# A change to a kernel

A Trainium2 kernel in raw Bass. Each change is traced through the code before it is run; then its result is given, and at the end why.

## The inputs

From the reference program:

~~~python
D_MODEL = 1024
BATCH = 1
SEQ = 512
DEPTH = 2
DEC_BATCH = 8
DEC_SEQ = 16
PAST_LEN = 128
CHUNK = 64
N_EVEN = (DEPTH + 1) // 2
N_ODD = DEPTH // 2
N_HEADS = 8
N_KV_HEADS = 2
Q_PER_KV = N_HEADS // N_KV_HEADS
HEAD_DIM = 64
ATTN_WIDTH = N_HEADS * HEAD_DIM
KV_WIDTH = N_KV_HEADS * HEAD_DIM
WINDOW = 128
WINDOW_CHUNKS = WINDOW // CHUNK
N_BUCKETS = 32
MAX_DISTANCE = 128
CONV_WIDTH = D_MODEL // 2
CONV_K = 3
IN_WIDTH = ATTN_WIDTH + 2 * KV_WIDTH + 3 * CONV_WIDTH
MIX_WIDTH = ATTN_WIDTH + CONV_WIDTH
SPLIT_POINTS = (ATTN_WIDTH, ATTN_WIDTH + KV_WIDTH, ATTN_WIDTH + 2 * KV_WIDTH,
                ATTN_WIDTH + 2 * KV_WIDTH + CONV_WIDTH, ATTN_WIDTH + 2 * KV_WIDTH + 2 * CONV_WIDTH)
POOL_SIZES = (2, 4, 8, 16)
POOL_GROUPS = len(POOL_SIZES)
POOL_GROUP = D_MODEL // POOL_GROUPS
POOL_MAX = max(POOL_SIZES)
D_FF = 2816
EPS = 1e-6
NEG = -1e30
kernel_name = "hybrid_streaming_encoder_step"
_drawn_inputs = setup_inputs
def setup_inputs(seed: int = 0) -> dict:
    key = jax.random.key(seed)
    ks = jax.random.split(key, 20)
    f32 = jnp.float32
    def nrm(k, shape, s):
        return s * jax.random.normal(k, shape, f32)
    lc = min(WINDOW, PAST_LEN)
    return {
        "x_prompt": nrm(ks[0], (BATCH, SEQ, D_MODEL), 1.0),
        "x_sample": nrm(ks[1], (DEC_BATCH, DEC_SEQ, D_MODEL), 1.0),
        "cache_attn_k": nrm(ks[2], (N_EVEN, DEC_BATCH, lc, N_KV_HEADS, HEAD_DIM), 1.0),
        "cache_attn_v": nrm(ks[3], (N_EVEN, DEC_BATCH, lc, N_KV_HEADS, HEAD_DIM), 1.0),
        "cache_conv": nrm(ks[4], (N_EVEN, DEC_BATCH, CONV_K - 1, CONV_WIDTH), 1.0),
        "cache_pool": nrm(ks[5], (N_ODD, DEC_BATCH, POOL_MAX - 1, D_MODEL), 1.0),
        "norm_g": 1.0 + nrm(ks[6], (DEPTH, 3, D_MODEL), 0.05),
        "ffn_w_gate": nrm(ks[7], (DEPTH, 2, D_MODEL, D_FF), D_MODEL ** -0.5),
        "ffn_w_up": nrm(ks[8], (DEPTH, 2, D_MODEL, D_FF), D_MODEL ** -0.5),
        "ffn_w_down": nrm(ks[9], (DEPTH, 2, D_FF, D_MODEL), D_FF ** -0.5),
        "mix_w_in": nrm(ks[10], (N_EVEN, D_MODEL, IN_WIDTH), D_MODEL ** -0.5),
        "mix_w_out": nrm(ks[11], (N_EVEN, MIX_WIDTH, D_MODEL), MIX_WIDTH ** -0.5),
        "conv_w": nrm(ks[12], (N_EVEN, CONV_K, CONV_WIDTH), CONV_K ** -0.5),
        "attn_sinks": nrm(ks[13], (N_EVEN, N_HEADS), 0.5),
        "rel_bias_table": nrm(ks[14], (N_BUCKETS, N_HEADS), 0.5),
        "pool_w": nrm(ks[15], (N_ODD, POOL_GROUPS, POOL_GROUP, POOL_GROUP), POOL_GROUP ** -0.5),
        "pool_scale": 1.0 + nrm(ks[16], (N_ODD, D_MODEL), 0.1),
        "final_norm_g": 1.0 + nrm(ks[17], (D_MODEL,), 0.05),
    }
def setup_inputs(seed=0):
    import zlib
    import numpy as np
    out = dict(_drawn_inputs(seed))
    spreads = {}
    factors = {'attn_sinks': 35.656, 'rel_bias_table': 2.917}
    for name, (base, spread) in spreads.items():
        noise = np.random.default_rng([zlib.crc32(name.encode()), seed]).standard_normal(out[name].shape)
        drawn = base * np.exp(spread * noise) if base else spread * noise
        out[name] = __import__('jax').numpy.asarray(drawn.astype(out[name].dtype))
    for name, factor in factors.items():
        out[name] = (out[name] * factor).astype(out[name].dtype)
    return out
~~~

## The kernel

This version passes the check below. Parts that the changes do not touch are left out, as marked.

~~~python
from contextlib import ExitStack
import numpy as np
import concourse.bass as bass
from concourse import mybir
F32 = mybir.dt.float32
F32R = mybir.dt.float32r
ACT = mybir.ActivationFunctionType
ALU = mybir.AluOpType
AX = mybir.AxisListType
P = 128
D_MODEL, D_FF = 1024, 2816
SEQ, STREAMS, T_NEW = 512, 8, 16
TOKENS = SEQ + STREAMS * T_NEW
HALF = TOKENS // 2
# ... lines 15 to 17 left out
PLAIN = GROUPS[0]
# ... lines 19 to 23 left out
CHUNK, WINDOW, HD = 64, 128, 64
NCHUNK = SEQ // CHUNK
# ... lines 26 to 29 left out
HIST = 15
# ... lines 31 to 38 left out
OUT_CHUNK = {"ffn0": 0, "mix": 32, "ffn1": 40, "ffn2": 72, "ffn3": 104}
OUT_LANDED = {"ffn0": (0, 16), "mix": (256, 48), "ffn1": (448, 16), "ffn2": (704, 16), "ffn3": (960, 16)}
FFN_INDEX = {"ffn0": 0, "ffn1": 1, "ffn2": 2, "ffn3": 3}
NORM = {"ffn0": 0, "mix": 1, "ffn1": 2, "ffn2": 3, "pool": 4, "ffn3": 5, "end": 6}
SPLIT_NORM = {0: 0, 1: 1, 2: 2, 3: 3, 5: 4}
ROWS_NORM = {4: 0, 6: 1}
FFN_PHASE = ("ffn0", "ffn1", "ffn2", "ffn3")
AFTER = {"ffn0": "mix", "mix": "ffn1", "ffn1": "ffn2", "ffn2": "pool", "pool": "ffn3", "ffn3": "end"}
V_REST, V_SCALE, V_CONV, V_ROWS = 48, 56, 64, 76
# ... lines 48 to 53 left out
ROW_TURNS = [(0, 0, P), (1, 0, P), (2, 0, P // 2), (2, P // 2, P), (3, 0, P), (4, 0, P)]
# ... lines 55 to 63 left out
def wait(eng, sem, value):
    if not isinstance(value, int) or value > 0:
        eng.wait_ge(sem, value)
# ... lines 67 to 79 left out
def pooling_bands():
    out = np.zeros((P, 2 * len(POOL_SIZES), BAND), np.float32)
    r, c = np.arange(P)[:, None], np.arange(P)[None, :]
    for i, w in enumerate(POOL_SIZES):
        near = (c - r >= 0) & (c - r < w)
        own, first = near / w - (r == c), near / np.minimum(c + 1, w) - (r == c)
        for at, matrix in ((0, own), (P + 16, first)):
# ... lines 87 to 91 left out
def build(nc, ins, outs):
    (x_prompt, x_sample, cache_k, cache_v, cache_conv, cache_pool, norm_g, w_gate, w_up, w_down, w_in, w_out,
     conv_w, sinks, bias_table, pool_w, pool_scale, final_g) = ins
    (y_prompt, y_sample, new_k_p, new_v_p, new_conv_p, new_pool_p, new_k_s, new_v_s, new_conv_s, new_pool_s) = outs
# ... lines 96 to 98 left out
    with ExitStack() as stack:
# ... lines 100 to 102 left out
        def over(name, shape, at, dt=F32):
            return nc.alloc_sbuf_tensor_at(name, shape, dt, offset=at)
# ... lines 105 to 122 left out
        arena = -(-nc.sbuf_base // 32) * 32
        A_HI, A_LO = arena + 24832, arena + 24832 + 20480
        OUT_HI = arena + 68352 + 2560
# ... lines 126 to 133 left out
        sums = over("sums", [P, 3, 4 * P], arena + 30720)
# ... lines 135 to 144 left out
        mix_f = [over(f"mix_f{i}", [P, 4, HALF], arena + 10240 * i + 5120) for i in range(3)]
        b11_f = over("b11_f", [P, 4, HALF], HID_LO + 4 * 2560)
        b22_f = over("b22_f", [P, 4, HALF], HID_HI + 4 * 2560)
        b21_f = over("b21_f", [P, 4, HALF], arena + 30720)
        b12_f = over("b12_f", [P, 4, HALF], arena + 20480)
# ... lines 150 to 156 stand in the diff
        probs = over("probs", [P, 2, 2, WINDOW + CHUNK + 1], arena + 16384)
        probs_t0 = over("probs_t0", [P, 2, 2, P], arena + 19488)
        probs_t1 = over("probs_t1", [P, 2, P], arena + 21536)
        probs_late = over("probs_late", [P, 2, 2, CHUNK], arena + 22560)
        bias_s = over("bias_s", [P, PAST + T_NEW], arena + 23584)
        u_tail = over("u_tail", [P, CONV_T, 18], arena + 24160)
        conv_hist = over("conv_hist", [P, CONV_T, 2 * STREAMS], arena + 24448)
        q_t = over("q_t", [P, 4 * TOKENS], OUT_HI)
        k_t = over("k_t", [P, TOKENS], OUT_HI + 10240)
# ... lines 166 to 188 left out
        psum = keep(nc.psum_tensor("psum", [P, 8, 512], F32))
        def sem(name):
            return keep(nc.semaphore(name))
# ... lines 192 to 200 left out
        out_hi_done, out_split = sem("out_hi_done"), sem("out_split")
# ... lines 202 to 214 left out
        kv_turned, kv_copied = sem("kv_turned"), sem("kv_copied")
# ... lines 216 to 219 left out
        tail_turned, tail_copied = sem("tail_turned"), sem("tail_copied")
        scores_mm, scores_biased, max_done, exp_done = sem("scores_mm"), sem("scores_biased"), sem("max_done"), sem("exp_done")
# ... lines 222 to 227 stand in the diff
        band_mm, band_hi, band_lo = sem("band_mm"), sem("band_hi"), sem("band_lo")
        xg_done, row_sums_mm, row_rms_done, row_rstd_done = sem("xg_done"), sem("row_sums_mm"), sem("row_rms_done"), sem("row_rstd_done")
        rows_turned, rows_left, rows_right = sem("rows_turned"), sem("rows_left"), sem("rows_right")
        kv_stored, conv_stored, rows_stored = sem("kv_stored"), sem("conv_stored"), sem("rows_stored")
        def cols(half, lo=0, hi=HALF):
            return slice(half * HALF + lo, half * HALF + hi)
# ... lines 234 to 241 left out
        def row_stats(part):
            return [(slice(0, P), slice(0, 2)), (slice(0, 64), slice(2, 3))] if part == 0 else [(slice(0, P), slice(2, 5))]
        def sums_bank(r, part):
            return 0 if (r, part) == (0, 1) else 6
        def sq(i):
# ... lines 247 to 254 stand in the diff
                r = slice(64 * kv, 64 * kv + 64)
                dst = a[r, 0:4, SEQ + s * T_NEW:SEQ + (s + 2) * T_NEW].rearrange("p j (s t) -> p s j t", s=2)
                src = psum[r, 7, 256:512].rearrange("p (s n) -> p s n", s=2)[:, :, 64 * kv:64 * kv + 64]
                views.append((dst, src.rearrange("p s (j t) -> p s j t", j=4)))
            return views
# ... lines 260 to 292 left out
        def _(sp):
# ... lines 294 to 299 left out
            def load_ffn_out(phase, layer, which, group, d):
                k0, k1 = sum(GROUPS[:group]), sum(GROUPS[:group + 1])
                wait(sp, out_split, OUT_CHUNK[phase] + 8 * group + d - 1)
                src = w_down[layer, which].rearrange("(k p) c -> p k c", p=P)[:, k0:k1, d * P:d * P + P]
                sp.dma_start(out_raw[:, d % 2, 0:k1 - k0], src).then_inc(out_landed[d % 2], 16)
            wi = w_in[0].rearrange("(k p) c -> p k c", p=P)
            def load_mix_in(c):
                n = IN_CHUNK["mix"] + c
                slot = n % 2
                in_free(sp, n)
                kind, j = MIX_CHUNKS[c]
                if kind == "q":
                    for g in range(2):
                        for t in range(2):
                            at = g * 256 + (2 * j + t) * 64
                            sp.dma_start(in_raw[:, slot, t, :, g * 64:g * 64 + 64], wi[:, :, at:at + 64]).then_inc(in_landed[slot], 16)
                    return
                at = {"kv": (512, 640), "conv": (1280 + 128 * j, 1792 + 128 * j), "gate": (768 + 256 * j, 896 + 256 * j)}[kind]
                for t in range(2):
                    sp.dma_start(in_raw[:, slot, t], wi[:, :, at[t]:at[t] + P]).then_inc(in_landed[slot], 16)
            def load_mix_out(d):
                slot = d % 2
                wait(sp, out_split, OUT_CHUNK["mix"] + d - 1)
                c = slice(d * P, d * P + P)
                for g in range(2):
                    sp.dma_start(out_raw[g * 64:g * 64 + 64, slot, 0:4],
                                 w_out[0, g * 256:g * 256 + 256, c].rearrange("(k p) c -> p k c", p=64)).then_inc(out_landed[slot], 16)
                sp.dma_start(out_raw[:, slot, 4:8],
                             w_out[0, 512:1024, c].rearrange("(k p) c -> p k c", p=P)).then_inc(out_landed[slot], 16)
            def load_pool():
                n = IN_CHUNK["pool"]
                in_free(sp, n)
                for t in range(2):
                    src = pool_w[0, 2 * t:2 * t + 2].rearrange("g (k p) c -> p (g k) c", p=P)
                    dst = in_raw[:, n % 2, t].rearrange("p (q m) c -> p q (m c)", m=2)
                    sp.dma_start(dst, src).then_inc(in_landed[n % 2], 16)
            def load_ffn(phase, layer, which, next_in, next_out):
                for g in range(4):
                    f0 = sum(GROUPS[:g]) + 2
                    for f in range(f0, f0 + GROUPS[g] - 2 * (g == 3)):
                        load_ffn_in(phase, layer, which, f)
                    if g == 3:
                        next_in()
                    for d in range(2, 8):
                        load_ffn_out(phase, layer, which, g, d)
                    if g < 3:
                        load_ffn_out(phase, layer, which, g + 1, 0)
                        load_ffn_out(phase, layer, which, g + 1, 1)
                    else:
                        next_out()
# ... lines 350 to 358 left out
            def load_x(tile, rows, columns, piece):
                rows, columns = slice(*rows), slice(*columns)
                src = x_prompt[0, tile * P:(tile + 1) * P] if tile < 4 else x_sample.rearrange("s t d -> (s t) d")
                sp.dma_start(x_nat[rows, tile, columns], src[rows, columns]).then_inc(start_landed[piece], 16)
            for piece, columns in enumerate(((0, 512), (512, 1024))):
                for tile, hi in ((0, P), (1, P), (2, 64)):
                    load_x(tile, (0, hi), columns, piece)
            load_ffn_in("ffn0", 0, 0, 1)
# ... lines 367 to 375 stand in the diff
            start_ffn_out("ffn1", 0, 1)
            load_ffn("ffn1", 0, 1, lambda: start_ffn_in("ffn2", 1, 0), lambda: start_ffn_out("ffn2", 1, 0))
            load_ffn("ffn2", 1, 0, pool_then_ffn3, lambda: start_ffn_out("ffn3", 1, 1))
            load_ffn_in("ffn3", 1, 1, 1)
            load_ffn("ffn3", 1, 1, lambda: None, lambda: None)
            for tile in range(5):
                turns = 6 + (1, 2, 4, 5, 6)[tile]
                sp.wait_ge(rows_left, turns)
                sp.wait_ge(rows_right, turns)
                dst = y_prompt[0, tile * P:(tile + 1) * P] if tile < 4 else y_sample.rearrange("s t d -> (s t) d")
                sp.dma_start(dst, y_nat[:, tile]).then_inc(stored, 16)
            sp.wait_ge(stored, 16 * 5)
            sp.wait_ge(conv_stored, 16 * 2)
            sp.wait_ge(kv_stored, 16 * 4)
            sp.wait_ge(rows_stored, 16 * 9)
        @block.tensor
        def _(pe):
            def product(dst, w_hi, w_lo, v_hi, v_lo, first, last):
                pe.matmul(dst, w_hi, v_hi, start=first, stop=False)
                pe.matmul(dst, w_hi, v_lo, start=False, stop=False)
                return pe.matmul(dst, w_lo, v_hi, start=False, stop=last)
# ... lines 397 to 399 left out
            def start_factor(part):
                pe.wait_ge(factors_done, part + 1)
                at = 0
# ... lines 403 to 429 left out
            def turn_x(i):
                half, d = i // 8, i % 8
                wait(pe, xg_lo_done, i - (3 if i < KT else 1))
                at = 0
# ... lines 434 to 448 left out
            def between_first(q):
                def between(t, k):
                    if q == 1:
                        if (t, k) == (0, 1):
                            pe.wait_ge(start_landed[2], 16 * 3)
                        if (t, k) == (0, 0):
                            pe.wait_ge(vec_landed, 16 * 3)
                            pe.wait_ge(vec_ready, 1)
                            rest = V_ROWS - V_REST
                            pe.transpose(psum[:, 7, V_REST:V_ROWS], rest_nat[:, :], ident[0:rest, 0:rest]).then_inc(vec_turned, 1)
# ... lines 459 to 486 left out
            def out_unit(c, d, group_k, v, half, weights, moving, before_k=lambda k: None, banks=2):
                wait(pe, out_split, c + 1)
# ... lines 489 to 494 left out
            def part(bank, slot, b):
                hi, lo, _ = block_parts[b]
# ... lines 497 to 513 left out
            def ffn(phase, index):
# ... lines 515 to 529 left out
                for g, gk in enumerate(GROUPS):
# ... lines 531 to 534 left out
                    rows = ROWS_NORM.get(NORM[after]) if g == 3 else None
# ... lines 536 to 567 left out
            def scores(t):
                wait(pe, scores_biased, t)
                if t == 0:
                    pe.wait_ge(in_read, IN_UNIT["mix"] + 4)
                if t == 4:
                    pe.wait_ge(in_read, IN_UNIT["mix"] + 6)
# ... lines 574 to 581 left out
                else:
                    for i in range(2):
                        s = 2 * (t - NCHUNK) + i
                        new = slice(SEQ + T_NEW * s, SEQ + T_NEW * (s + 1))
                        for kv in range(2):
                            r = slice(64 * kv, 64 * kv + 64)
                            q = q_t[r, 4 * SEQ + 64 * s:4 * SEQ + 64 * (s + 1)]
                            pe.matmul(psum[r, 4, 192 * i:192 * i + PAST], q, ck_t[r, s, :], start=True, stop=True)
                            last = pe.matmul(psum[r, 4, 192 * i + PAST:192 * i + PAST + T_NEW], q, k_t[r, new],
                                             start=True, stop=True)
                last.then_inc(scores_mm, 1)
            def blocks(t):
                n = min(t + 1, 3) * CHUNK if t < NCHUNK else PAST + T_NEW
                return [(0, min(n, P))] + ([(P, n - P)] if n > P else [])
# ... lines 596 to 601 stand in the diff
                        keys = slice(1 + k0, 1 + k0 + nk)
                        if t < NCHUNK and b == 0:
                            for kv in range(2):
                                at = (2 * kv + pair) * P
                                last = pe.transpose(psum[0:nk, 6, at:at + P], probs[:, kv, pair, keys], ident[:, :])
                        elif t < NCHUNK:
                            last = pe.transpose(psum[:, 7, pair * P:pair * P + P], probs_late[:, pair].rearrange("p v k -> p (v k)"), ident[:, :])
                        else:
# ... lines 610 to 634 stand in the diff
                    values(i - 2)
            def attention_step(i):
                if 0 <= i - 1 < ATTN_UNITS:
# ... lines 638 to 640 left out
            for step, (c, half) in enumerate(MIX_UNITS):
                n = IN_CHUNK["mix"] + c
# ... lines 643 to 647 left out
                if step == 2:
                    pe.wait_ge(in_read, IN_UNIT["mix"] + 2)
                    pe.wait_ge(rstd_done, 4)
                    for c8 in range(NCHUNK):
                        w = P if c8 < NCHUNK - 1 else CHUNK
                        last = pe.transpose(psum[0:w, 6 + c8 // 4, (c8 % 4) * P:(c8 % 4 + 1) * P],
                                            v_t[:, c8 * CHUNK:c8 * CHUNK + w], ident[:, :])
                    last.then_inc(kv_turned, 1)
                    for i, src in enumerate((k_t[:, SEQ - P:SEQ], k_t[:, SEQ:], v_t[:, SEQ:])):
                        last = pe.transpose(psum[:, 4, i * P:(i + 1) * P], src, ident[:, :])
# ... lines 658 to 663 stand in the diff
                    last.then_inc(vs_turned, 1)
                    pe.wait_ge(cache_landed, 16 * 3)
                    for j in range(CONV_T):
                        last = pe.transpose(psum[:, 4, j * 16:(j + 1) * 16], cconv_nat[:, j * P:(j + 1) * P], ident[0:16, 0:16])
                    last.then_inc(cconv_turned, 1)
                if step == 4:
# ... lines 670 to 692 left out
            def band(i):
# ... lines 694 to 705 left out
                dst = psum[:, 4 + (i + 2) % 4]
                c = slice(d * P, d * P + P)
                own, first = (bands[:, 2 * g, HALF + at:HALF + at + P + HIST] for at in (0, P + 16))
# ... lines 709 to 745 left out
        def _(act):
# ... lines 747 to 755 left out
            def rows_out(r, i):
                tile, lo, hi = ROW_TURNS[i]
                act.wait_ge(rows_turned, 6 * r + i + 1)
                act.wait_ge(row_rstd_done, 2 * (r + 1) + (1 if i < 3 else 2))
                act.activation((h_rows, y_nat)[r][lo:hi, tile, 0:512], psum[lo:hi, 2 * rows_pair(r, i)], ACT.Copy,
                               scale=row_rstd[lo:hi, tile:tile + 1]).then_inc(rows_left, 1)
            def square(i, tile, lo, hi, b):
                columns = slice(0, D_MODEL) if b is None else slice(512 * b, 512 * b + 512)
                wait(act, squared, i - 1)
                act.activation(squares[lo:hi, i % 2, columns], x_nat[lo:hi, tile, columns], ACT.Square,
                               accum_out=sq_sums[lo:hi, b or 0, tile:tile + 1]).then_inc(squared, 1)
# ... lines 767 to 774 left out
            def first_hi(t, b):
                act.activation(in_hi[:, 0, t, 4 * b:4 * b + 4], in_raw[:, 0, t, 4 * b:4 * b + 4], ACT.Copy).then_inc(in_hi_done if b else first_hi_done, 1)
            def in_hi_tile(slot, t):
                act.activation(in_hi[:, slot, t], in_raw[:, slot, t], ACT.Copy).then_inc(in_hi_done, 1)
# ... lines 779 to 782 left out
            def out_hi_split(to, d, value, k, used):
                act.wait_ge(out_landed[d % 2], value)
                wait(act, out_mm, used)
                act.activation(to[:, d % 2, 0:k], out_raw[:, d % 2, 0:k], ACT.Copy).then_inc(out_hi_done, 1)
            def fast_hi_split(to, src):
                act.activation(weight_slots(in_hi, *to), src, ACT.Copy).then_inc(fast_hi, 1)
            def block_split(name):
                hi, _, made = block_parts[name]
                act.activation(hi[:], made[:], ACT.Copy).then_inc(block_hi, 1)
# ... lines 792 to 798 left out
            def start_tile(i):
                half, d = i // 8, i % 8
                act.wait_ge(x_turned, i + 1)
                act.activation(x[:, d, cols(half)], psum[:, turn_bank(i), 0:HALF], ACT.Copy).then_inc(x_ready, 1)
                act.activation(xg_hi[:, d, cols(half)], psum[:, turn_bank(i), 0:HALF], ACT.Copy, scale=vec[:, d:d + 1]).then_inc(xg_hi_done, 1)
            def weights_early(index, f, parts=(0, 1, 2)):
                s, n = fast_chunk(index, f), IN_CHUNK[FFN_PHASE[index]] + f
                first = f == PLAIN
# ... lines 807 to 850 left out
            def ffn(phase, index):
# ... lines 852 to 875 left out
                for g, gk in enumerate(GROUPS):
                    f0 = sum(GROUPS[:g])
                    for f in range(f0, f0 + gk) if g else ():
# ... lines 879 to 885 left out
                        act.activation(p1[:, :], psum[:, 0, 0:HALF], ACT.Copy).then_inc(p1_done, 1)
# ... lines 887 to 896 left out
                    rows = ROWS_NORM.get(NORM[after]) if g == 3 else None
                    for i in range(4):
                        v = OUT_UNIT[phase] + 16 * g + 4 * i
                        for q in range(4):
                            if rows is not None and (i, q) == (3, 3):
                                act.wait_ge(*((conv_stored, 16 * 2), (rows_stored, 16 * 9))[rows])
# ... lines 903 to 939 left out
            act.activation(vec[:, 0:V_REST], psum[:, 7, 0:V_REST], ACT.Copy).then_inc(vec_ready, 1)
# ... lines 941 to 967 left out
            act.activation(vec[:, V_REST:], psum[:, 7, V_REST:V_ROWS], ACT.Copy).then_inc(vec_ready, 1)
            act.wait_ge(line_mm, 1)
            act.activation(line[:, :], psum[0:8, 6, 0:LINE], ACT.Copy).then_inc(line_ready, 1)
# ... lines 971 to 979 left out
            def exps(t):
                act.wait_ge(max_done, t + 1)
                if t < NCHUNK:
                    n = min(t + 1, 3) * CHUNK + 1
                    for kv in range(2):
                        for pair in range(2):
                            q = 2 * kv + pair
                            act.activation(probs[:, kv, pair, 0:n], probs[:, kv, pair, 0:n], ACT.Exp,
                                           bias=stats[:, 0, q:q + 1], accum_out=stats[:, 1, q:q + 1]).then_inc(exp_done, 1)
                else:
                    n = PAST + T_NEW + 1
                    for i in range(2):
                        act.activation(probs[:, 0, i, 0:n], probs[:, 0, i, 0:n], ACT.Exp,
                                       bias=stats[:, 0, i:i + 1], accum_out=stats[:, 1, i:i + 1]).then_inc(exp_done, 2)
            def copy_probs(t):
# ... lines 995 to 1007 stand in the diff
                for dst, src in attn_views(t, a_hi):
                    last = act.activation(dst, src, ACT.Copy)
# ... lines 1010 to 1018 left out
            def split_weights(step):
                if step >= 0 and MIX_UNITS[step][1]:
                    act.wait_ge(in_mm, IN_UNIT["mix"] + step + 1)
# ... lines 1022 to 1024 left out
            for step, (c, half) in enumerate(MIX_UNITS):
# ... lines 1026 to 1036 left out
                if kind == "gate":
                    if branch == 0:
                        act.wait_ge(kv_stored, 16 * 4)
                    for t in range(2):
                        act.wait_ge(branch_done, branch + 1)
                        act.activation(a_hi[:, 4 + 2 * j + t, cols(half)], t2[:, t], ACT.Copy).then_inc(branch_hi, 1)
# ... lines 1043 to 1051 stand in the diff
                    act.wait_ge(vs_turned, 1)
                    act.activation(vs_nat[:, :], psum[0:T_NEW, 6:8].rearrange("p a (b c) -> p (a b) c", b=4), ACT.Copy).then_inc(cache_copied, 1)
                    act.wait_ge(cconv_turned, 1)
                    act.activation(conv_hist[:, :, :], psum[:, 4, 0:64].rearrange("p (a b) -> p a b", a=4), ACT.Copy).then_inc(cache_copied, 1)
                if step == 4:
                    act.wait_ge(ck_turned, 1)
                    act.activation(ck_t[:, :], psum[:, 6:8].rearrange("p a (b c) -> p (a b) c", b=4), ACT.Copy).then_inc(cache_copied, 1)
                if step > ATTN_FROM:
# ... lines 1060 to 1070 left out
            act.activation(conv_rows[:, :], psum[0:18, 7, :], ACT.Copy).then_inc(tail_copied, 1)
# ... lines 1072 to 1080 left out
            for i in range(2 * KT + 4):
                if i in (4, 5, 6):
                    rows_out(0, i - 1)
                if i < 2 * KT:
                    act.wait_ge(band_mm, i + 1)
                    act.activation(a_hi[:, i % KT, cols(i // KT)], psum[:, 4 + (i + 2) % 4, 0:HALF], ACT.Copy).then_inc(band_hi, 1)
# ... lines 1087 to 1097 left out
        def _(dve):
            def in_lo_tile(slot, c, t):
                dve.wait_ge(in_hi_done, 2 * c + t + 1)
                dve.tensor_tensor(in_lo[:, slot, t], in_raw[:, slot, t], in_hi[:, slot, t].bitcast(F32), ALU.subtract).then_inc(in_split, 1)
# ... lines 1102 to 1104 left out
            def out_lo_split(to_hi, to_lo, slot, c, k):
                wait(dve, out_hi_done, c + 1)
                dve.tensor_tensor(to_lo[:, slot, 0:k], out_raw[:, slot, 0:k], to_hi[:, slot, 0:k].bitcast(F32), ALU.subtract).then_inc(out_split, 1)
            def fast_lo_split(value, to, src):
                dve.wait_ge(fast_hi, value)
                dve.tensor_tensor(weight_slots(in_lo, *to), src, weight_slots(in_hi, *to).bitcast(F32), ALU.subtract).then_inc(fast_split, 1)
            def block_split(index, name):
                hi, lo, made = block_parts[name]
                dve.wait_ge(block_hi, 7 * index + BLOCKS.index(name) + 1)
                dve.tensor_tensor(lo[:], made[:], hi[:].bitcast(F32), ALU.subtract).then_inc(block_lo, 1)
# ... lines 1115 to 1119 left out
            def toward_norm(m, p, d, half, v=None):
# ... lines 1121 to 1127 left out
                if m in SPLIT_NORM:
                    sm = SPLIT_NORM[m]
                    wait(dve, xg_hi_done, 16 * sm + p + 1)
                    dve.scalar_tensor_tensor(xg_lo[:, d, cols(half)], x[:, d, cols(half)], vec[:, bass.ds(8 * m + d, 1)],
                                             xg_hi[:, d, cols(half)].bitcast(F32), ALU.mult, ALU.subtract).then_inc(xg_lo_done, 1)
            def start_low(i):
                half, d = i // 8, i % 8
                dve.wait_ge(xg_hi_done, i + 1)
                dve.scalar_tensor_tensor(xg_lo[:, d, cols(half)], psum[:, turn_bank(i), 0:HALF], vec[:, d:d + 1],
                                         xg_hi[:, d, cols(half)].bitcast(F32), ALU.mult, ALU.subtract).then_inc(xg_lo_done, 1)
            def first_low(t, b):
                dve.wait_ge(in_hi_done if b else first_hi_done, t + 1)
                dve.tensor_tensor(in_lo[:, 0, t, 4 * b:4 * b + 4], in_raw[:, 0, t, 4 * b:4 * b + 4],
                                  in_hi[:, 0, t, 4 * b:4 * b + 4].bitcast(F32), ALU.subtract).then_inc(in_split if b else first_split, 1)
# ... lines 1142 to 1174 left out
            def rows_out(r, i):
                tile, lo, hi = ROW_TURNS[i]
                dve.wait_ge(rows_turned, 6 * r + i + 1)
                dve.tensor_scalar((h_rows, y_nat)[r][lo:hi, tile, 512:1024], psum[lo:hi, 2 * rows_pair(r, i) + 1],
                                  row_rstd[lo:hi, tile:tile + 1], None, ALU.mult).then_inc(rows_right, 1)
# ... lines 1180 to 1212 left out
            def ffn(phase, index):
# ... lines 1214 to 1218 left out
                for pair in range(PLAIN // 2):
                    for q in range(4):
# ... lines 1221 to 1241 left out
                        if pair == 0:
                            if q == 0 and index > 0:
                                dve.wait_ge(kv_stored, 16 * 4)
# ... lines 1245 to 1278 left out
                for g, gk in enumerate(GROUPS):
# ... lines 1280 to 1301 left out
                    rows = ROWS_NORM.get(NORM[after]) if g == 3 else None
                    for i in range(4):
                        v = OUT_UNIT[phase] + 16 * g + 4 * i
                        for q, (b, half) in enumerate(out_order(g, i)):
                            if rows is not None and (i, q) == (3, 3):
                                dve.wait_ge(*((conv_stored, 16 * 2), (rows_stored, 16 * 9))[rows])
# ... lines 1308 to 1358 left out
            start_factors(1)
            start_low(15)
            start_factor(1)
# ... lines 1362 to 1367 stand in the diff
                if t < NCHUNK:
                    dve.tensor_copy(probs[:, :, :, 0:1], sink_p[:])
                    for kv in range(2):
                        last = dve.scalar_tensor_tensor(probs[:, kv, :, 1:1 + n],
                                                        psum[:, 4 + kv, 0:384].rearrange("p (a k) -> p a k", a=2)[:, :, 0:n], SCALE,
                                                        bias_p[:, kv, :, WINDOW + CHUNK - n:], ALU.mult, ALU.add)
                    rows = probs[:, :, :, 0:1 + n]
                    negmax, width = stats[:, 0, 0:4].rearrange("p (a b) -> p a b", a=2), 4
                else:
# ... lines 1377 to 1381 left out
                    rows = probs[:, 0, :, 0:1 + n]
                    negmax, width = stats[:, 0, 0:2], 2
                last.then_inc(scores_biased, 1)
                dve.wait_ge(scores_biased, t + 1)
# ... lines 1386 to 1391 stand in the diff
                early = min(n, P) if t < NCHUNK else n
                for q in range(width):
                    row = probs[:, q // 2, q % 2, 1:1 + early]
# ... lines 1395 to 1410 left out
            dve.wait_ge(ss_done, 16 * NORM["mix"])
# ... lines 1412 to 1416 left out
            for step, (c, half) in enumerate(MIX_UNITS):
# ... lines 1418 to 1442 left out
                if kind == "conv":
# ... lines 1444 to 1468 left out
                    if half:
                        dve.tensor_copy(u_tail[:, j, 0:2], u_p[:, j % 2, SEQ:SEQ + 2])
                        dve.tensor_copy(u_tail[:, j, 2:18].rearrange("p (s t) -> p s t", s=STREAMS),
                                        u_s[:, j % 2, :, T_NEW:]).then_inc(tail_kept, 1)
                        tails += 1
                if kind == "gate":
# ... lines 1475 to 1482 left out
                        dve.tensor_tensor(t2[:, t], t2[:, t], conv_y[:, 2 * j + t, cols(half)], ALU.mult).then_inc(branch_done, 1)
                    for t in range(2):
                        dve.wait_ge(branch_hi, branch + t + 1)
# ... lines 1486 to 1491 stand in the diff
                    attention_step(step - ATTN_FROM - 1)
                if step == len(MIX_UNITS) - 2:
                    for d in range(2):
                        out_lo_split(out_hi, out_lo, d, OUT_CHUNK["mix"] + d, 8)
# ... lines 1496 to 1509 left out
            for i in range(2 * KT + 5):
# ... lines 1511 to 1515 left out
                if i < 2 * KT:
                    c = cols(i // KT)
                    dve.wait_ge(band_hi, i + 1)
                    dve.tensor_tensor(a_lo[:, i % KT, c], psum[:, 4 + (i + 2) % 4, 0:HALF], a_hi[:, i % KT, c].bitcast(F32),
                                      ALU.subtract).then_inc(band_lo, 1)
# ... lines 1521 to 1531 left out
        def _(pool):
            def less(index, made, a, b, last):
                pool.wait_ge(block_made, 8 * index + MADE[last])
                pool.tensor_tensor(made[:], a[:], b[:], ALU.subtract).then_inc(block_made, 1)
            def block_and_weight_sums(phase, index):
# ... lines 1537 to 1540 left out
                for f in range(PLAIN, FT):
# ... lines 1542 to 1549 left out
                    pool.tensor_tensor(sums[:, 1], raw[:, 0], raw[:, 2], ALU.subtract).then_inc(sum_done, 1)
# ... lines 1551 to 1553 left out
                    pool.tensor_tensor(sums[:, 0], raw[:, 2], raw[:, 0], ALU.subtract).then_inc(sum_done, 1)
                    pool.wait_ge(sum_done, 4 * s + 3)
                    wait(pool, fast_split, 4 * s)
                    pool.tensor_tensor(sums[:, 2], raw[:, 1], sums[:, 0], ALU.subtract).then_inc(sum_done, 1)
# ... lines 1558 to 1564 left out
            pool.dma_start(line_dram, line[:, None, :].to_broadcast([8, CHUNK, LINE])).then_inc(line_stored, 16)
            for h in range(8):
                kv, pair, g = h // 4, h // 2 % 2, h % 2
                pool.dma_start(sink_s[h * T_NEW:(h + 1) * T_NEW, :],
                               bass.AP(sinks.tensor, h, [[0, T_NEW], [1, 1]])).then_inc(bias_landed, 16)
                pool.dma_start(sink_p[g * 64:g * 64 + 64, kv, pair, :],
                               bass.AP(sinks.tensor, h, [[0, CHUNK], [1, 1]])).then_inc(bias_landed, 16)
            pool.wait_ge(line_stored, 16)
            block_and_weight_sums("ffn0", 0)
            pool.wait_ge(out_mm, OUT_UNIT["mix"])
# ... lines 1575 to 1577 left out
            for h in range(8):
                kv, pair, g = h // 4, h // 2 % 2, h % 2
                pool.dma_start(bias_s[h * T_NEW:(h + 1) * T_NEW, :],
                               bass.AP(line_dram.tensor, h * CHUNK * LINE + CHUNK - 1, [[LINE - 1, T_NEW], [1, PAST + T_NEW]])).then_inc(bias_landed, 16)
                pool.dma_start(bias_p[g * 64:g * 64 + 64, kv, pair, :],
                               bass.AP(line_dram.tensor, h * CHUNK * LINE + CHUNK - 1, [[LINE - 1, CHUNK], [1, WINDOW + CHUNK]])).then_inc(bias_landed, 16)
# ... lines 1584 to 1590 stand in the diff
            pool.dma_start(new_conv_p[0, 0], conv_rows[0:2, :]).then_inc(conv_stored, 16)
            pool.dma_start(new_conv_s[0].rearrange("s t c -> (s t) c"), conv_rows[2:18, :]).then_inc(conv_stored, 16)
            block_and_weight_sums("ffn1", 1)
# ... lines 1594 to 1601 left out
            for i in range(STREAMS):
                pool.dma_start(new_pool_s[0, i], h_rows[i * T_NEW + 1:(i + 1) * T_NEW, 4]).then_inc(rows_stored, 16)
# ... lines 1604 to 1610 left out
def kernel(**inputs):
# ... lines 1612 to 1615 left out
    for name in INPUTS:
        a = np.ascontiguousarray(inputs[name])
        arrays[f"in_{name}"] = a
        ins.append(nc.dram_tensor(f"in_{name}", a.shape, mybir.dt.from_np(a.dtype), kind="ExternalInput").ap())
    for i, shape in enumerate(OUTPUTS):
        outs.append(nc.dram_tensor(f"out_{i}", shape, F32, kind="ExternalOutput").ap())
# ... lines 1622 to 1624 left out
~~~

## The check

Each version is built for the chip and then run in the instruction-level simulator with its race detector on. The run must end, and the outputs must be finite and agree with the reference within bounds. A version can fail by a data race, a semaphore race, a deadlock, NaN or inf, wrong values, a read of memory that it has not written, or a refusal by the build. The simulator fills memory that was never written with NaN and refuses most reads of bytes that still belong to an earlier tile.

## Change 1, to the kernel above

~~~diff
--- before.py
+++ after.py
@@ -150,7 +150,13 @@
         a_hi = over("a_hi", [P, 8, TOKENS], A_HI, F32R)
         a_lo = over("a_lo", [P, 8, TOKENS], A_LO, F32R)
         t2 = over("t2", [P, 2, HALF], arena + 65792)
-        v_nat = over("v_nat", [P, NCHUNK, P], arena)
+        v_hi = over("v_hi", [P, NCHUNK, P], arena, F32R)
+        v_lo = over("v_lo", [P, NCHUNK, P], OUT_HI + 16384, F32R)
+        probs_lo0 = over("probs_lo0", [P, 2, 2, P], OUT_HI + 20480, F32R)
+        probs_lo1 = over("probs_lo1", [P, 2, P], OUT_HI + 22528, F32R)
+        v_last = over("v_last", [P, P], OUT_HI + 23552)
+        probs_hi0 = over("probs_hi0", [P, 2, 2, P], arena + 19488, F32R)
+        probs_hi1 = over("probs_hi1", [P, 2, P], arena + 21536, F32R)
         vs_nat = over("vs_nat", [T_NEW, STREAMS, P], arena + 4096)
         ck_t = over("ck_t", [P, STREAMS, P], arena + 8192)
         cv_nat = over("cv_nat", [P, STREAMS, P], arena + 12288)
@@ -222,6 +228,7 @@
         max_found, ident_cleared = sem("max_found"), sem("ident_cleared")
         inv_done, probs_done, probs_turned, probs_copied = sem("inv_done"), sem("probs_done"), sem("probs_turned"), sem("probs_copied")
         values_mm, attn_hi, attn_lo = sem("values_mm"), sem("attn_hi"), sem("attn_lo")
+        v_split, probs_split = sem("v_split"), sem("probs_split")
         sum_done, fast_hi, fast_split = sem("sum_done"), sem("fast_hi"), sem("fast_split")
         prod_mm, p1_done, evac_done, gate_done = sem("prod_mm"), sem("p1_done"), sem("evac_done"), sem("gate_done")
         block_made, block_hi, block_lo = sem("block_made"), sem("block_hi"), sem("block_lo")
@@ -247,8 +254,12 @@
             return t1[:, i]
         def attn_views(t, a):
             if t < NCHUNK:
-                dst = a[:, 0:4, t * CHUNK:(t + 1) * CHUNK].rearrange("p (a g) q -> p a g q", a=2)
-                return [(dst, psum[:, 7, 256:512].rearrange("p (a g q) -> p a g q", a=2, g=2))]
+                views = []
+                for kv in range(2):
+                    r = slice(64 * kv, 64 * kv + 64)
+                    dst = a[r, 0:4, t * CHUNK:(t + 1) * CHUNK].rearrange("p (a g) q -> p a g q", a=2)
+                    views.append((dst, psum[r, 7 - kv, 256:512].rearrange("p (a g q) -> p a g q", a=2, g=2)))
+                return views
             s = 2 * (t - NCHUNK)
             views = []
             for kv in range(2):
@@ -367,9 +378,13 @@
             for tile, lo in ((2, 64), (3, 0), (4, 0)):
                 load_x(tile, (lo, P), (0, D_MODEL), 2)
             start_ffn_out("ffn0", 0, 0)
-            load_ffn("ffn0", 0, 0, lambda: (load_mix_in(0), load_mix_in(1)), lambda: (load_mix_out(0), load_mix_out(1)))
+            load_ffn("ffn0", 0, 0, lambda: (load_mix_in(0), load_mix_in(1)), lambda: None)
             for c in range(2, 9):
                 load_mix_in(c)
+            sp.wait_ge(values_mm, NCHUNK)
+            sp.wait_ge(kv_stored, 16 * 4)
+            load_mix_out(0)
+            load_mix_out(1)
             start_ffn_in("ffn1", 0, 1)
             for d in range(2, 8):
                 load_mix_out(d)
@@ -596,6 +611,7 @@
             def turn_probs(t):
                 pe.wait_ge(probs_done, t + 1)
                 wait(pe, probs_copied, t)
+                wait(pe, probs_split, min(t, NCHUNK))
                 wait(pe, attn_lo, t)
                 for pair in range(2):
                     for b, (k0, nk) in enumerate(blocks(t)):
@@ -610,25 +626,29 @@
                             last = pe.transpose(psum[0:nk, 6 + b, pair * P:pair * P + P], probs[:, 0, pair, keys], ident[:, :])
                 last.then_inc(probs_turned, 1)
             def values(t):
-                pe.wait_ge(probs_copied, t + 1)
+                if t < NCHUNK:
+                    pe.wait_ge(v_split, 2)
+                    pe.wait_ge(probs_split, t + 1)
+                else:
+                    pe.wait_ge(probs_copied, t + 1)
                 wait(pe, attn_lo, t)
                 for i in range(2):
                     for b, (k0, nk) in enumerate(blocks(t)):
                         first, last_block = b == 0, b == len(blocks(t)) - 1
                         if t < NCHUNK:
-                            r = slice(64 * i, 64 * i + 64)
                             if b == 0:
-                                v, moving = v_nat[0:nk, max(t - 2, 0), r], probs_t0[0:nk, i].rearrange("p a q -> p (a q)")
+                                rows, c8 = slice(0, nk), max(t - 2, 0)
+                                hi, lo = (z[rows, i].rearrange("p a q -> p (a q)") for z in (probs_hi0, probs_lo0))
                             else:
-                                rows = slice(64 * i, 64 * i + nk)
-                                v, moving = v_nat[rows, t - i, r], probs_t1[rows].rearrange("p a q -> p (a q)")
-                            dst = psum[r, 7, 256:512]
+                                rows, c8 = slice(64 * i, 64 * i + nk), t - i
+                                hi, lo = (z[rows].rearrange("p a q -> p (a q)") for z in (probs_hi1, probs_lo1))
+                            last = product(psum[:, 7 - i, 256:512], v_hi[rows, c8], v_lo[rows, c8], hi, lo, first, last_block)
                         else:
                             s = 2 * (t - NCHUNK) + i
                             v = cv_nat[:, s, :] if b == 0 else vs_nat[:, s, :]
                             moving = probs_t0[0:nk, 0, i] if b == 0 else probs_t1[0:nk, i]
                             dst = psum[:, 7, 256 + P * i:256 + P * i + P]
-                        last = pe.matmul(dst, v, moving, start=first, stop=last_block)
+                            last = pe.matmul(dst, v, moving, start=first, stop=last_block)
                 last.then_inc(values_mm, 1)
             def attention_values(i):
                 if 0 <= i - 2 < ATTN_UNITS:
@@ -658,6 +678,7 @@
                     last.then_inc(kv_turned, 1)
                 if step == 3:
                     pe.wait_ge(kv_copied, 3)
+                    pe.wait_ge(v_split, 2)
                     for s in range(STREAMS):
                         last = pe.transpose(psum[0:T_NEW, 6 + s // 4, (s % 4) * P:(s % 4 + 1) * P],
                                             v_t[:, SEQ + s * T_NEW:SEQ + (s + 1) * T_NEW], ident[:, :])
@@ -995,13 +1016,12 @@
                 act.wait_ge(probs_turned, t + 1)
                 if t < NCHUNK:
                     full = P if t > 0 else CHUNK
-                    last = act.activation(probs_t0[0:full].rearrange("p v a q -> p (v a q)"), psum[0:full, 6, :], ACT.Copy)
-                    rest = 0 if t < 2 else P
+                    last = act.activation(probs_hi0[0:full].rearrange("p v a q -> p (v a q)"), psum[0:full, 6, :], ACT.Copy)
+                    if t >= 2:
+                        last = act.activation(probs_hi1[:].rearrange("p a q -> p (a q)"), psum[:, 7, 0:2 * P], ACT.Copy)
                 else:
                     act.activation(probs_t0[:, 0].rearrange("p a q -> p (a q)"), psum[:, 6, 0:2 * P], ACT.Copy)
-                    rest = T_NEW
-                if rest:
-                    last = act.activation(probs_t1[0:rest].rearrange("p a q -> p (a q)"), psum[0:rest, 7, 0:2 * P], ACT.Copy)
+                    last = act.activation(probs_t1[0:T_NEW].rearrange("p a q -> p (a q)"), psum[0:T_NEW, 7, 0:2 * P], ACT.Copy)
                 last.then_inc(probs_copied, 1)
             def attn_out(t):
                 act.wait_ge(values_mm, t + 1)
@@ -1043,9 +1063,11 @@
                         branch += 1
                 if step == 2:
                     act.wait_ge(kv_turned, 1)
-                    act.activation(v_nat[:, 0:4], psum[:, 6].rearrange("p (a b) -> p a b", a=4), ACT.Copy).then_inc(kv_copied, 1)
-                    act.activation(v_nat[:, 4:7], psum[:, 7, 0:384].rearrange("p (a b) -> p a b", a=3), ACT.Copy)
-                    act.activation(v_nat[0:64, 7], psum[0:64, 7, 384:512], ACT.Copy).then_inc(kv_copied, 1)
+                    act.activation(v_hi[:, 0:4], psum[:, 6].rearrange("p (a b) -> p a b", a=4), ACT.Copy).then_inc(kv_copied, 1)
+                    act.wait_ge(out_split, OUT_CHUNK["mix"])
+                    act.activation(v_last[:, :], psum[:, 7, 256:384], ACT.Copy)
+                    act.activation(v_hi[:, 4:7], psum[:, 7, 0:384].rearrange("p (a b) -> p a b", a=3), ACT.Copy)
+                    act.activation(v_hi[0:64, 7], psum[0:64, 7, 384:512], ACT.Copy).then_inc(kv_copied, 1)
                     act.wait_ge(kv_turned, 2)
                     act.activation(kv_rows[:, :], psum[:, 4, 0:384].rearrange("p (a b) -> p a b", a=3), ACT.Copy).then_inc(kv_copied, 1)
                 if step == 3:
@@ -1362,6 +1384,23 @@
             ffn("ffn0", 0)
             def keys(t):
                 return min(t + 1, 3) * CHUNK if t < NCHUNK else PAST + T_NEW
+            def probs_low(t):
+                if not 0 <= t < NCHUNK:
+                    return
+                dve.wait_ge(probs_copied, t + 1)
+                full = P if t > 0 else CHUNK
+                last = dve.tensor_tensor(probs_lo0[0:full].rearrange("p v a q -> p (v a q)"), psum[0:full, 6, :],
+                                         probs_hi0[0:full].rearrange("p v a q -> p (v a q)").bitcast(F32), ALU.subtract)
+                if t >= 2:
+                    last = dve.tensor_tensor(probs_lo1[:].rearrange("p a q -> p (a q)"), psum[:, 7, 0:2 * P],
+                                             probs_hi1[:].rearrange("p a q -> p (a q)").bitcast(F32), ALU.subtract)
+                last.then_inc(probs_split, 1)
+            def values_low():
+                dve.wait_ge(kv_copied, 1)
+                dve.tensor_tensor(v_lo[:, 0:4], psum[:, 6].rearrange("p (a b) -> p a b", a=4), v_hi[:, 0:4].bitcast(F32), ALU.subtract).then_inc(v_split, 1)
+                dve.wait_ge(kv_copied, 2)
+                dve.tensor_tensor(v_lo[:, 4:7], psum[:, 7, 0:384].rearrange("p (a b) -> p a b", a=3), v_hi[:, 4:7].bitcast(F32), ALU.subtract)
+                dve.tensor_tensor(v_lo[0:64, 7], psum[0:64, 7, 384:512], v_hi[0:64, 7].bitcast(F32), ALU.subtract).then_inc(v_split, 1)
             def bias_scores(t):
                 dve.wait_ge(scores_mm, t + 1)
                 n = keys(t)
@@ -1386,6 +1425,7 @@
                 dve.tensor_reduce(negmax, rows, AX.X, ALU.max).then_inc(max_found, 1)
                 dve.wait_ge(max_found, t + 1)
                 dve.tensor_scalar(stats[:, 0, 0:width], stats[:, 0, 0:width], -1.0, None, ALU.mult).then_inc(max_done, 1)
+                probs_low(t - 1)
                 dve.wait_ge(exp_done, 4 * (t + 1))
                 dve.reciprocal(stats[:, 2, 0:width], stats[:, 1, 0:width]).then_inc(inv_done, 1)
                 dve.wait_ge(inv_done, t + 1)
@@ -1486,6 +1526,8 @@
                         dve.tensor_tensor(a_lo[:, 4 + 2 * j + t, cols(half)], t2[:, t],
                                           a_hi[:, 4 + 2 * j + t, cols(half)].bitcast(F32), ALU.subtract).then_inc(branch_lo, 1)
                     branch += 2
+                if step == 2:
+                    values_low()
                 if step == ATTN_FROM + 1:
                     dve.wait_ge(bias_landed, 16 * 32)
                 if step > ATTN_FROM:
@@ -1584,7 +1626,7 @@
             pool.memset(u_p[:, :, 0:2], 0.0).then_inc(u_cleared, 1)
             pool.wait_ge(kv_copied, 3)
             pool.dma_start(new_k_p[0, 0].rearrange("t n d -> t (n d)"), kv_rows[:, 0]).then_inc(kv_stored, 16)
-            pool.dma_start(new_v_p[0, 0].rearrange("t n d -> t (n d)"), v_nat[:, 6]).then_inc(kv_stored, 16)
+            pool.dma_start(new_v_p[0, 0].rearrange("t n d -> t (n d)"), v_last[:, :]).then_inc(kv_stored, 16)
             pool.dma_start(new_k_s[0].rearrange("s t n d -> (s t) (n d)"), kv_rows[:, 1]).then_inc(kv_stored, 16)
             pool.dma_start(new_v_s[0].rearrange("s t n d -> (s t) (n d)"), kv_rows[:, 2]).then_inc(kv_stored, 16)
             pool.wait_ge(tail_copied, 1)
~~~

### Trace

1. Hunks in order.
 - Allocation: `v_nat` becomes `v_hi` (F32R, `arena`). `v_lo`, `probs_lo0`, `probs_lo1` and `v_last` are placed at OUT_HI+16384, +20480, +22528 and +23552. `probs_hi0`/`probs_hi1` take the addresses of `probs_t0`/`probs_t1`.
 - Semaphores: `v_split`, `probs_split`.
 - `attn_views`: head group kv read from bank 7-kv.
 - SP: `load_mix_out(0)`, `(1)` move behind `values_mm` 8 and `kv_stored` 64.
 - PE: `turn_probs` and `values` get new waits, and chunk values use `product`; step 3 waits `v_split` 2.
 - ACT: `copy_probs` writes the hi tiles; step 2 writes `v_hi` and `v_last` and waits `out_split`.
 - DVE: `probs_low` and `values_low`, with calls in `bias_scores` and at step 2.
 - Pool: `new_v_p` is stored from `v_last`.

2. Addresses. `v_lo` is 8·128·4 = 4096 bytes, ending at +20480. `probs_lo0` is 2048, to +22528; `probs_lo1` is 1024, to +23552; `v_last` is 512, to +24064. None overlaps another. `q_t` and `k_t` end at +12800. The allocation of `out_raw` is left out; two slots of 8·128·4 bytes make 8192, and the moved SP loads fit `out_raw` spanning +16384 to +24576. No printed line names another occupant.

3. Could `v_lo` or `v_last` overwrite ffn0 data in `out_raw`? ACT waits `out_split` ≥ OUT_CHUNK["mix"] = 32 before `v_last`. Ffn0 makes 4 groups × 8 = 32 increments, each after the subtract that reads `out_raw`, itself after `out_hi_done`. `values_low` waits only `kv_copied` 1 before its first write, but that follows PE transposes issued after ffn0's out units, and `out_unit` waits `out_split` c+1, the last being 32. Ordered both ways, and the count is reachable since DVE finishes ffn0 before mix.

4. Could the next `out_raw` load hit live tiles? SP waits `values_mm` 8, so values(0..7) have finished reading `v_lo` and both probs_lo tiles. `kv_stored` 64 covers the `v_last` DMA, because all four stores must post 16 each. `load_mix_out` follows. Closed.

5. Does the SP wait make a cycle? `load_mix_out(0)` feeds `out_hi_split`, then DVE's `out_lo_split` at step `len(MIX_UNITS) - 2`. The names and overlay indicate that `out_hi` shares OUT_HI with `q_t`, which scores(11) still reads, so that split has to come after scores(11). values(7) is issued at i = 9, two attention steps earlier. Mix weight chunks 2 to 8 are loaded before the wait. Pool's stores need `kv_copied` 3 from step 2. No dependency points back to mix output weights.

6. V split banks. PE turns c8 0..3 to bank 6 and 4..7 to bank 7. ACT copies bank 6 and increments `kv_copied` to 1; DVE then reads bank 6 while ACT reads bank 7. DVE reads bank 7 after `kv_copied` 2, when ACT goes to bank 4. PE's step-3 transposes into 6 and 7 wait `v_split` 2. The Trainium skill's PSUM page says that two engines on one bank and quadrant collide even when both read; this handover keeps them apart. `v_last` takes columns 256:384, which is c8 = 6, tokens 384 to 511, as `v_nat[:, 6]` held.

7. Question: can `probs_low(t-1)` in `bias_scores(t)` deadlock? It waits `probs_copied` t, which needs turn_probs(t-1), which needs `attn_lo` t-1, made on DVE itself. `bias_scores(t)` rewrites `probs` after only `scores_mm` t+1, with no wait on `probs_turned`. The passing code can protect that overwrite only if PE issues turn_probs(t-1) before scores(t). Then `scores_mm` t+1 already implies the turn and the attention low part of t-2. What remains is ACT's `copy_probs(t-1)`; should `exps(t)` precede it, `max_done` t+1 is incremented before `probs_low`. No cycle. The last chunk's low part, t = 7, runs inside bias_scores(8), and values(7) comes at step i = 9.

8. Probability sizes by trip. t = 0: one block, nk = 64; hi, lo and the values operand all use rows 0:64, with v chunk 0. t = 1: 128 rows, chunk 0. t = 2: block 0 is chunk 0, block 1 has nk = 64; i = 0 uses rows 0:64 of chunk 2 (tokens 128 to 191), and i = 1 rows 64:128 of chunk 1, the same tokens. t = 7: chunk 5, then chunk 7 rows 0:64 or chunk 6 rows 64:128. The unwritten lower half of chunk 7 is never read, and `probs_hi1` is first read at t = 2, when it is written.

9. Output of values. The weights now have 128 columns, so bank 7 receives both heads' V times kv-0 probabilities and bank 6 the same for kv 1. `attn_views` reads rows 0:64 of bank 7 and rows 64:128 of bank 6: the correct pairs. Each bank holds one accumulation group, started by the first matmul of block 0. The start in bank 6 overwrites columns 256:512 of the turned probabilities; `probs_split` t+1 shows that ACT and DVE have both read them.

10. Reuse. turn_probs(t) overwrites banks 6 and 7 after `attn_lo` t and `probs_split` t. `copy_probs(t)` overwrites `probs_hi0` only after that turn, hence after values(t-1). At t = 8 `probs_t0` takes the same bytes after `attn_lo` 8, and `min(t, NCHUNK)` keeps the wait at 8, the final count. The decode path still copies 16 rows to `probs_t1`, and its reads keep `probs_copied`.

11. Operand legality. ACT and DVE write the F32R tiles, and the subtracts read them with `bitcast(F32)`, the form used for `a_hi`. Each DVE instruction has one PSUM input and one SBUF input. Matmul operands share base partition 0 or 64. hi·hi + hi·lo + lo·hi retains more than one rounded product.

12. Weighing. The riskiest new access is values(t) writing bank 6 over turned probabilities; `pe.wait_ge(probs_split, t + 1)` closes it. The remaining doubt is the left-out occupants of the overlaid bytes and the left-out ordering inside the attention steps. The forecast is a pass.

Verdict before the run: it passes the check (chance of passing: 80 in 100).

### Result

The version passed the check. It also gave the right result on a Trainium2 chip.

## Why change 1 passed

A near version failed with a data race:

~~~text
PsumBankConflict: PSUM bank conflict (core 0): PE WRITE(psum) and the earlier PE WRITE(psum) both use PSUM bank 7, partitions 0-31, and nothing orders them: the earlier instruction is PE instruction #3520 and engine PE is only synchronized with PE instructions through #3490. PSUM collision: two Tensor Engine matmuls from different row tiles (stationary operands at SBUF partitions 0 and 64, tiling mode 64x128) write the same PSUM bank quadrant (partitions 0-127 and 0-127) without ordering. The PE array runs different row tiles of one tiling mode concurrently; on trn2 this is NRT error 1004 (PSUM_COLLISION) at 4 or more fp32 columns per matmul and silently wrong sums at 1-2 columns.
[cut]
~~~

From that version to this one:

~~~diff
--- before.py
+++ after.py
@@ -259,6 +259,5 @@
                     r = slice(64 * kv, 64 * kv + 64)
                     dst = a[r, 0:4, t * CHUNK:(t + 1) * CHUNK].rearrange("p (a g) q -> p a g q", a=2)
-                    at = 256 * (1 - kv)
-                    views.append((dst, psum[r, 7, at:at + 256].rearrange("p (a g q) -> p a g q", a=2, g=2)))
+                    views.append((dst, psum[r, 7 - kv, 256:512].rearrange("p (a g q) -> p a g q", a=2, g=2)))
                 return views
             s = 2 * (t - NCHUNK)
@@ -644,6 +643,5 @@
                                 rows, c8 = slice(64 * i, 64 * i + nk), t - i
                                 hi, lo = (z[rows].rearrange("p a q -> p (a q)") for z in (probs_hi1, probs_lo1))
-                            at = 256 * (1 - i)
-                            last = product(psum[:, 7, at:at + 256], v_hi[rows, c8], v_lo[rows, c8], hi, lo, first, last_block)
+                            last = product(psum[:, 7 - i, 256:512], v_hi[rows, c8], v_lo[rows, c8], hi, lo, first, last_block)
                         else:
                             s = 2 * (t - NCHUNK) + i
~~~

The change could most easily have broken in the chunk values. For t ≥ 2 the second block has `rows, c8 = slice(64 * i, 64 * i + nk), t - i` with nk = 64, so the stationary operand starts at partition 0 for i = 0 and at partition 64 for i = 1. These are two row tiles. The new weights `v_hi[rows, c8]` have all 128 columns, so each product writes all 128 partitions of its bank.

The line that keeps this right is `product(psum[:, 7 - i, 256:512], ...)`: i = 0 writes bank 7 and i = 1 writes bank 6. The near version wrote `psum[:, 7, at:at + 256]` with `at = 256 * (1 - i)`, disjoint columns of one bank. Its message names exactly that: stationary operands at SBUF partitions 0 and 64, tiling mode 64x128, both writing bank 7, unordered.

The deciding rule is in the message and in the Trainium skill's PSUM page: different row tiles must not write one bank and quadrant at once, and disjoint columns do not help. In the old kernel `dst = psum[r, 7, 256:512]` put the two heads in different partitions, hence different quadrants.

`attn_views` follows with bank `7 - kv`, and `pe.wait_ge(probs_split, t + 1)` frees bank 6 columns 256:512 first.

The trace in hindsight. Step 9 holds the decisive lines: it puts the two heads in banks 7 and 6 with the matching reads. It does not give the reason, that the two operands are different row tiles; step 11 comes near with "Matmul operands share base partition 0 or 64" and goes no further. Step 12 therefore ranks the overwrite of bank 6 as the riskiest access, a real risk that `probs_split` closes, but not the one the near version met.

Steps 2 and 4 rested on left-out allocations, steps 5 and 7 on the overlay and attention order inferred from unprinted lines. The pass, and the right result on the chip, settle those doubts for this version.

To carry over. When a change widens a matmul's output to all 128 partitions while its stationary operands start at partitions 0 and 64 in one tiling mode, check that those unordered matmuls write different PSUM banks; disjoint columns of one bank are not enough.
